# A change to a kernel

A Trainium2 kernel in raw Bass. Each change is traced through the code before it is run; then its result is given, and at the end why.

## The inputs

From the reference program:

~~~python
D_MODEL = 1024
BATCH = 1
SEQ = 256
DEPTH = 2
GRID_W = 64
CTX_LEN = 256
CHUNK = 128
A_GROUPS = 4
A_W = D_MODEL // 2
A_GROUP_DIM = A_W // A_GROUPS
B_HEAD_DIM = 64
B_W = D_MODEL // 2
B_HEADS = B_W // B_HEAD_DIM
WIN_H = 8
WIN_W = 16
MIX_IN = 2 * A_W + 3 * B_W
MIX_OUT = A_W + B_W
CONV_K = 31
CONV_W = D_MODEL
FFN = 4 * D_MODEL
N_EVEN = (DEPTH + 1) // 2
N_ODD = DEPTH // 2
EPS = 1e-6
NEG = -1e30
DEPTH_2 = 1
HEAD_DIM = 64
MOBA_HEADS = 8
DSA_HEADS = 8
N_HEADS = MOBA_HEADS + DSA_HEADS
MIX_WIDTH = N_HEADS * HEAD_DIM
MOBA_WIDTH = MOBA_HEADS * HEAD_DIM
DSA_WIDTH = DSA_HEADS * HEAD_DIM
MOBA_BLOCK = 256
MOBA_TOPK = 3
IDX_HEADS = 4
IDX_DIM = 64
DSA_TOPK_MAX = 256
N_BUCKETS = 32
MAX_DISTANCE = 4096
PEER_HEADS = 8
PEER_NKEYS = 128
PEER_EXPERTS = PEER_NKEYS * PEER_NKEYS
PEER_DKEY = 256
PEER_TOPK = 16
Q_CHUNK = 128
T_CHUNK = 128
PROJ_WIDTH = 3 * MOBA_WIDTH + 3 * DSA_WIDTH + IDX_HEADS * IDX_DIM + IDX_DIM + IDX_HEADS
_drawn_inputs = setup_inputs
def setup_inputs(seed=0):
    out = dict(first_inputs(seed))
    for name, value in second_inputs(seed + 1).items():
        if name != "x":
            out[name + "_2"] = value
    return out
def setup_inputs(seed=0):
    import zlib
    import numpy as np
    out = dict(_drawn_inputs(seed))
    spreads = {}
    factors = {'ln_v_g': 5.24,
     'b_sp': 2.967,
     'rpb': 8.0,
     'b_pw1': 8.0,
     'b_dw': 6.36,
     'ln_c_g': 4.646,
     'ln_c_b': 8.0,
     'b_pw2': 7.309,
     'b_ada_2': 3.113,
     'norm_attn_2': 6.692,
     'norm_ffn_2': 6.301,
     'norm_final_2': 2.798}
    for name, (base, spread) in spreads.items():
        noise = np.random.default_rng([zlib.crc32(name.encode()), seed]).standard_normal(out[name].shape)
        drawn = base * np.exp(spread * noise) if base else spread * noise
        out[name] = __import__('jax').numpy.asarray(drawn.astype(out[name].dtype))
    for name, factor in factors.items():
        out[name] = (out[name] * factor).astype(out[name].dtype)
    return out
~~~

## The kernel

This version passes the check below. Parts that the changes do not touch are left out, as marked.

~~~python
from contextlib import ExitStack
import concourse.bass as bass
from concourse import mybir
F32 = mybir.dt.float32
F32R = mybir.dt.float32r
U32 = mybir.dt.uint32
ALU = mybir.AluOpType
ACT = mybir.ActivationFunctionType
AX = mybir.AxisListType
NEG = -1e30
GONE = -3e38
EPS = 1e-6
SLOTS = 3
SPLITS = 3
COLS = [("c", 8), ("cc", 8), ("c2", 8), ("bm0", 48), ("bm1", 48), ("bm2", 48), ("ng", 32), ("lng", 4),
        ("bpw1", 16), ("wdw", 248), ("bdw", 8), ("lcg", 8), ("lcb", 8), ("bpw2", 8), ("na", 8), ("nf", 8), ("fg", 8)]
class Engine:
    def __init__(self, name, eng, sem):
        self.name, self.eng, self.sem, self.n, self.seen = name, eng, sem, 0, {}
    def wait(self, *marks):
        for m in marks:
            if m is None:
                continue
            if isinstance(m, list):
                self.wait(*m)
                continue
            key, sem, v = m
            if self.seen.get(key, 0) < v:
                self.eng.wait_ge(sem, v)
                self.seen[key] = v
    def did(self, ins):
        self.n += 1
        ins.then_inc(self.sem, 1)
        return (self.name, self.sem, self.n)
class Place:
    def __init__(self, ap, name=None, sem=None):
        self.ap, self.name, self.sem, self.n, self.free, self.here = ap, name, sem, 0, [], None
class Rota:
    def __init__(self, places):
        self.places, self.at = places, -1
    def next(self):
        self.at = (self.at + 1) % len(self.places)
        return self.places[self.at]
def program(nc, A, out):
    ctx = ExitStack()
    with ctx:
        def sb(name, shape, dt=F32):
            return ctx.enter_context(nc.sbuf_tensor(name, shape, dt))
        def sem(name):
            return ctx.enter_context(nc.semaphore(name))
        PE = Engine("pe", nc.tensor, sem("s_pe"))
        V = Engine("v", nc.vector, sem("s_v"))
        S = Engine("s", nc.scalar, sem("s_s"))
        G = Engine("g", nc.gpsimd, sem("s_g"))
        SP = Engine("sp", nc.sync, None)
        te, ve, se, ge = nc.tensor, nc.vector, nc.scalar, nc.gpsimd
# ... lines 57 to 59 left out
        HID = sb("HID", [128, 7168])
# ... lines 61 to 73 left out
        M = sb("M", [128, 4, 48])
# ... lines 75 to 80 left out
        def esb(name, shape, dt=F32):
            return early.enter_context(nc.sbuf_tensor(name, shape, dt))
        hH, hL = esb("hH", [128, 8, 256], F32R), esb("hL", [128, 8, 256], F32R)
        XB = esb("XB", [128, 4096], F32R)
        XH = XB[:, 0:2048].rearrange("p (k t) -> p k t", k=8)
        XL = XB[:, 2048:4096].rearrange("p (k t) -> p k t", k=8)
        WB = esb("WB", [128, SPLITS, 2, 1024], F32R)
        ring = esb("ring", [128, SLOTS, 4096])
        def f(ap):
            return ap.bitcast(F32)
        col, at = {}, 0
# ... lines 92 to 94 left out
        banks = [ctx.enter_context(nc.psum_tensor(f"ps{i}", [128, 512], F32)) for i in range(8)]
# ... lines 96 to 98 left out
        def bank():
            return (psum4 if use4[0] else psum6).next()
        OB = B8[6:]
        slots = Rota([Place(ring[:, i, :], f"slot{i}", sem(f"s_slot{i}")) for i in range(SLOTS)])
        n_once = [0]
        def once(dst, src, eng=SP, *marks):
            n_once[0] += 1
            s = sem(f"s_once{n_once[0]}")
            eng.wait(*marks)
            eng.eng.dma_start(dst, src).then_inc(s, 16)
            return (f"once{n_once[0]}", s, 16)
        def load(src):
            p = slots.next()
            SP.wait(*p.free)
            p.n += 16
            nc.sync.dma_start(p.ap, src).then_inc(p.sem, 16)
            p.here = (p.name, p.sem, p.n)
            p.free = []
            return p
# ... lines 118 to 144 left out
        plan = [(name, i, kind, u) for name, i, kind in plan for u in range(4)]
        splits = Rota([Place(WB[:, i, :, :]) for i in range(SPLITS)])
        ready, slot, pool_helps = [], [None], [True]
        def split_next():
            name, i, kind, u = plan.pop(0)
            if u == 0:
                slot[0] = load(A[name][i])
            w = slot[0]
            p = splits.next()
            if kind == "toks":
                src, shape = w.ap[:, 1024 * u:1024 * u + 1024], lambda x: x
            elif kind == "rows":
                src, shape = w.ap.rearrange("p (k c) -> p k c", k=8)[:, :, 128 * u:128 * u + 128], \
                    lambda x: x.rearrange("p (k c) -> p k c", k=8)
            else:
                src, shape = w.ap.rearrange("p (k c) -> p k c", k=4)[:, :, 256 * u:256 * u + 256], \
                    lambda x: x.rearrange("p (k c) -> p k c", k=4)
            hi, lo = p.ap[:, 0, :], p.ap[:, 1, :]
            S.wait(w.here, *p.free)
            t = S.did(se.activation(shape(hi), src, ACT.Copy))
            E = G if u == 3 and pool_helps[0] else V
            E.wait(w.here, t, *p.free)
            t = E.did(E.eng.tensor_tensor(shape(lo), src, f(shape(hi)), ALU.subtract))
            w.free.append(t)
            ready.append((name, u, hi, lo, t, p))
        def take(name):
            while len(ready) < SPLITS and plan:
                split_next()
            got = ready.pop(0)
            assert got[0] == name
            PE.wait(got[4])
            return got[2], got[3], got[5]
        for b in range(4):
            w = load(A["wm0"][b])
            p = bank()
            PE.wait(m_sc[0], m_sc[1], w.here, *p.free)
            for m in range(4):
                for kt in range(8):
                    mm = te.matmul(p.ap[:, 2 * m:2 * m + 2], w.ap[:, kt * 512 + m * 128:kt * 512 + m * 128 + 128],
                                   sc3[:, 0:2, kt], start=(kt == 0), stop=(kt == 7))
            t = PE.did(mm)
            w.free = [t]
            V.wait(t, m_cols)
            pv = p.ap[:, 0:8].rearrange("p (m c) -> p c m", c=2)
            t1 = V.did(ve.tensor_tensor(M[:, 0, 4 * b:4 * b + 4], pv[:, 0, :], col["bm0"][:, 4 * b:4 * b + 4], ALU.add))
            t2 = V.did(ve.tensor_tensor(M[:, 3, 4 * b:4 * b + 4], pv[:, 1, :], col["bm0"][:, 4 * b:4 * b + 4], ALU.add))
            p.free = [t1, t2]
            m_M0 = t2
        m_M = {}
        acc_free = [None, None]
        def mod_units():
            na = 0
            for layer, src, sci, cgs in ((0, "um0", 0, range(2, 6)), (1, "um1", 0, range(6)), (2, "um2", 2, range(6))):
                for ci, cg in enumerate(cgs):
                    a, na = na % 2, na + 1
                    for kp in range(2):
                        w = load(A[src][ci * 2 + kp])
                        V.wait(w.here, m_sc[sci])
                        for k4 in range(4):
                            kt = 4 * kp + k4
                            wk = w.ap[:, k4 * 1024:k4 * 1024 + 1024]
                            if kt == 0:
                                V.wait(acc_free[a])
                                t = V.did(ve.tensor_scalar(acc[:, a, :], wk, sc3[:, sci, 0:1], None, ALU.mult))
                            else:
                                V.wait(t)
                                t = V.did(ve.scalar_tensor_tensor(out=acc[:, a, :], in0=wk, scalar=sc3[:, sci, kt:kt + 1],
                                                                  in1=acc[:, a, :], op0=ALU.mult, op1=ALU.add))
                        w.free = [t]
                        if kp == 0:
                            yield
                    p = bank()
                    PE.wait(t, m_ones, *p.free)
                    for j in range(8):
                        mm = te.matmul(p.ap[:, j:j + 1], acc[:, a, j * 128:j * 128 + 128], ones[:, 0:1], start=True, stop=True)
                    t = PE.did(mm)
                    acc_free[a] = t
                    V.wait(t)
                    t = V.did(ve.tensor_tensor(M[:, layer, 8 * cg:8 * cg + 8], p.ap[:, 0:8],
                                               col[f"bm{layer}"][:, 8 * cg:8 * cg + 8], ALU.add))
                    p.free = [t]
                    m_M[(layer, cg)] = t
                    if layer == 2 and cg == 5:
                        for half in range(2):
                            c = slice(half * 512, half * 512 + 512)
                            p = bank()
                            PE.wait(m_ones, *p.free)
                            t = PE.did(te.matmul(p.ap[:, :], ones[:], acc[:, a, c], start=True, stop=True))
                            V.wait(t, m_g2b)
                            t = V.did(ve.tensor_tensor(g2row[:, c], p.ap[:, :], g2row[:, c], ALU.add))
                            p.free = [t]
                            m_g2row.append(t)
                    yield
        m_g2b = once(g2row[:], A["g2b"].partition_broadcast(128), S)
        m_g2row = []
        units = mod_units()
        def mods(n=1):
            for _ in range(n):
                next(units, None)
        nb = [0]
        def rstd(p, scale=1.0):
            i = nb[0] % 2
            nb[0] += 1
            r = rr[:, i, :]
            t = V.did(ve.tensor_scalar(r, p.ap[:, 0:256], scale, EPS, ALU.mult, ALU.add))
            p.free = [t]
            S.wait(t)
            t = S.did(se.activation(r, r, ACT.Sqrt))
            V.wait(t)
            t = V.did(ve.reciprocal(r, r))
            return r, t
        sq_free = []
        def moments(src, marks):
            p = bank()
            S.wait(sq_free)
            for kt in range(8):
                S.wait(marks[kt])
                t = S.did(se.activation(sq[:, kt, :], src[:, kt, :], ACT.Square))
                PE.wait(t, m_onesn, *(p.free if kt == 0 else []))
                mm = te.matmul(p.ap[:, 0:256], onesn[:], sq[:, kt, :], start=(kt == 0), stop=(kt == 7))
            V.wait(PE.did(mm))
            return p
        def norm(src, marks, a, m_a, b, m_b, hi, lo):
            r, t = rstd(moments(src, marks))
            V.wait(t, m_a)
            out_marks = []
            for kt in range(8):
                t = V.did(ve.scalar_tensor_tensor(out=sq[:, kt, :], in0=src[:, kt, :], scalar=a[:, kt:kt + 1],
                                                  in1=r, op0=ALU.mult, op1=ALU.mult))
                S.wait(t, m_b)
                t1 = S.did(se.activation(hi[:, kt, :], sq[:, kt, :], ACT.Identity, bias=b[:, kt:kt + 1]))
                V.wait(t1, t)
                out_marks.append(V.did(ve.scalar_tensor_tensor(out=lo[:, kt, :], in0=sq[:, kt, :], scalar=b[:, kt:kt + 1],
                                                               in1=f(hi[:, kt, :]), op0=ALU.add, op1=ALU.subtract)))
            sq_free[:] = [t1, out_marks[-1]]
            return out_marks
        def norm_plain(src, marks, a, dst):
            r, t = rstd(moments(src, marks))
            V.wait(t)
            return [V.did(ve.scalar_tensor_tensor(out=dst[:, kt, :], in0=src[:, kt, :], scalar=a[:, kt:kt + 1],
                                                  in1=r, op0=ALU.mult, op1=ALU.mult)) for kt in range(8)]
        na = [0]
        def affine(layer, half, g, mark):
            i = na[0] % 6
            na[0] += 1
            V.wait(mark)
            t = V.did(ve.scalar_tensor_tensor(out=ab[:, i, :], in0=M[:, layer, 24 * half + 8:24 * half + 16], scalar=1.0,
                                              in1=g, op0=ALU.add, op1=ALU.mult))
            return ab[:, i, :], t, M[:, layer, 24 * half:24 * half + 8]
        def rows_of(name, outs, tiles=4):
            for m in range(tiles):
                wh, wl, place = take(name)
                for hi, lo, marks, use in outs:
                    p = bank()
                    PE.wait(*p.free)
                    for kt in range(8):
                        PE.wait(marks[kt])
                        c = slice(kt * 128, kt * 128 + 128)
                        te.matmul(p.ap[:, 0:256], wh[:, c], hi[:, kt, :], start=(kt == 0), stop=False)
                        te.matmul(p.ap[:, 0:256], wh[:, c], lo[:, kt, :], start=False, stop=False)
                        mm = te.matmul(p.ap[:, 0:256], wl[:, c], hi[:, kt, :], start=False, stop=(kt == 7))
                    t = PE.did(mm)
                    place.free = [t]
                    p.free = [use(m, p.ap[:, 0:256], t)]
        def toks_of(name, outs):
            bk = [(o, j, bank()) for o in outs for j in range(2)]
            for u in range(4):
                wh, wl, place = take(name)
                for (hi, lo, marks, use), j, p in bk:
                    PE.wait(*(p.free if u == 0 else []))
                    for i in range(2):
                        kt = 2 * u + i
                        PE.wait(marks[kt])
                        c, r = slice(i * 512, i * 512 + 512), slice(j * 128, j * 128 + 128)
                        te.matmul(p.ap[:, :], hi[:, kt, r], wh[:, c], start=(kt == 0), stop=False)
                        te.matmul(p.ap[:, :], hi[:, kt, r], wl[:, c], start=False, stop=False)
                        mm = te.matmul(p.ap[:, :], lo[:, kt, r], wh[:, c], start=False, stop=(kt == 7))
                    t = PE.did(mm)
                    place.free = [t]
                    if u == 3:
                        p.free = [use(j, p.ap[:, :], t)]
        turn = [0]
        def copy(dst, src, t, scale=None):
            turn[0] += 1
            if turn[0] % 2:
                S.wait(t)
                return S.did(se.activation(dst, src, ACT.Copy))
            V.wait(t)
            return V.did(ve.tensor_copy(dst, src))
# ... lines 334 to 342 left out
        gsq = HID[:, 6144:6656]
        gm = HID[:, 6656:7168]
        gel = cT.rearrange("p k t -> p (k t)")[:, 0:1024].rearrange("p (j c) -> p j c", j=2)
        t_gel = [None, None]
        def use(j, ps, t):
            S.wait(t)
            t_gel[j] = S.did(se.activation(gel[:, j, :], ps, ACT.Gelu_apprx_tanh))
            return t_gel[j]
        toks_of("w_in", [(hH, hL, h_m, use)])
        mods()
        t_u = []
        def use(m, ps, t):
            S.wait(t)
            t_u.append(S.did(se.activation(uT[:, m, :], ps, ACT.Gelu_apprx_tanh)))
            return t_u[-1]
        rows_of("w_in", [(hH, hL, h_m, use)])
        mods()
        t_gn = []
        for j in range(2):
            gv = gel[:, j, :].rearrange("p (g c) -> p g c", g=4)
# ... lines 363 to 366 left out
            V.wait(V.did(ve.tensor_scalar(mu, mu, 1.0 / 128, None, ALU.mult)))
            V.wait(V.did(ve.tensor_tensor(gv, gv, mu.unsqueeze(2).broadcast_to([128, 4, 128]), ALU.subtract)))
            V.wait(V.did(ve.tensor_tensor(sv, gv, gv, ALU.mult)))
            V.wait(V.did(ve.tensor_reduce(var, sv, AX.X, ALU.add)))
# ... lines 371 to 378 left out
        def use(m, ps, t):
            t_q.append(copy(qT[:, m, :], ps, t))
            return t_q[-1]
        rows_of("w_in", [(hH, hL, h_m, use)])
        mods()
        t_k = []
        def keep(dst, marks, c=slice(0, 256)):
            def use(m, ps, t):
                marks.append(copy(dst[:, m, c], ps, t))
                return marks[-1]
            return use
        rows_of("w_in", [(hH, hL, h_m, keep(kT, t_k)), (XH, XL, hc_m, keep(kT, t_k, slice(256, 512)))])
        mods()
        t_v = []
        toks_of("w_in", [(hH, hL, h_m, keep(vN[:, 0:2, :], t_v, slice(0, 512))),
                         (XH, XL, hc_m, keep(vN[:, 2:4, :], t_v, slice(0, 512)))])
        mods()
        def to_cat(base, n, src, t):
            c = slice(n * 128, n * 128 + 128)
            s3 = src.rearrange("p (g c) -> p g c", g=4)
            S.wait(t)
            t = S.did(se.activation(XH[:, base:base + 4, c], s3, ACT.Copy))
            V.wait(t)
            t = V.did(ve.tensor_tensor(XL[:, base:base + 4, c], s3, f(XH[:, base:base + 4, c]), ALU.subtract))
            V.wait(t)
            return t
        t_cat = []
        for n in range(2):
# ... lines 407 to 417 left out
            p.free = [t1]
            V.wait(t1)
            t = V.did(ve.tensor_tensor(gm.rearrange("p (g c) -> p g c", g=4), gsq.rearrange("p (g c) -> p g c", g=4),
                                       uT[:, :, n * 128:n * 128 + 128], ALU.mult))
            t = to_cat(0, n, gm, t)
        t_cat.append(t)
        def attend(units, keys, q_of, k_of, v_of, score, base, marks):
            st, done = {}, []
            PE.wait(m_id, marks)
            def head(i):
# ... lines 428 to 433 left out
                prev = st.get(i - 2)
                V.wait(t, prev and prev["t_tr"])
                S.wait(t, prev and prev["t_tr"])
                ts = score(n, h, p.ap, Pb)
                p.free = list(ts)
# ... lines 439 to 444 left out
            def turned(i):
# ... lines 446 to 453 left out
                eng = V if i % 2 else S
                eng.wait(t, st[i - 2]["t_o"] if i >= 2 else None)
                if i % 2:
                    t = V.did(ve.tensor_copy(PT2[:, i % 2, 0:nk], p.ap[:, 0:nk]))
# ... lines 458 to 461 left out
            def summed(i):
                n, h = units[i]
                nj = keys(n) // 128
                o = OB[n]
                PE.wait(st[i]["t_pt"], *(o.free if h == 0 else []))
                for j in range(nj):
                    mm = te.matmul(o.ap[:, h * 64:h * 64 + 64], PT2[:, i % 2, j * 128:j * 128 + 128], v_of(h, j),
# ... lines 469 to 471 left out
                if h == 7:
                    V.wait(t, st[i]["t_p"], done)
                    t1 = V.did(ve.reciprocal(sums[:, 8 * n:8 * n + 8], sums[:, 8 * n:8 * n + 8]))
                    V.wait(t1)
                    t1 = V.did(ve.tensor_tensor(On[:].rearrange("p (h d) -> p h d", h=8), o.ap.rearrange("p (h d) -> p h d", h=8),
                                                sums[:, 8 * n:8 * n + 8].unsqueeze(2).broadcast_to([128, 8, 64]), ALU.mult))
                    o.free = [t1]
                    p = bank()
                    PE.wait(t1, *p.free)
                    for j in range(4):
                        mm = te.transpose(p.ap[:, j * 128:j * 128 + 128], On[:, j * 128:j * 128 + 128], ident[:])
# ... lines 483 to 495 left out
        def score(n, h, ps, Pb):
            t2 = S.did(se.activation(Pb[:, 256:512], ps[:, 256:512], ACT.Copy, scale=0.125))
            V.wait(t2)
            t1 = V.did(ve.scalar_tensor_tensor(out=Pb[:, 0:256], in0=ps[:, 0:256], scalar=0.125, in1=bv[:, h, n, :],
                                               op0=ALU.mult, op1=ALU.add))
            return [t1, t2]
# ... lines 502 to 508 left out
        def residual(kt0, gate, m_g):
            def use(m, ps, t):
                kt = kt0 + m
                V.wait(t, m_g, x_m[kt])
                x_m[kt] = V.did(ve.scalar_tensor_tensor(out=xT[:, kt, :], in0=ps, scalar=gate[:, kt:kt + 1],
                                                        in1=xT[:, kt, :], op0=ALU.mult, op1=ALU.add))
                return x_m[kt]
            return use
        for b in range(2):
            rows_of("w_out", [(XH, XL, [t_cat] * 8, residual(4 * b, M[:, 0, 16:24], m_M[(0, 2)]))])
            mods()
        mods()
        relu = HID[:, 0:2048].rearrange("p (b m t) -> p b m t", b=2, m=4)
        def mlp(layer, g, w1, w2):
            a, t_a, b = affine(layer, 1, g, [m_M[(layer, 3)], m_M[(layer, 4)]])
            h_m = norm(xT, x_m, a, t_a, b, m_M[(layer, 3)], hH, hL)
            use4[0] = True
            t_h = {}
            last = residual(0, M[:, layer, 40:48], None)
            down_done = {}
            def down(s):
                hi = XB[:, 2048 * (s % 2):2048 * (s % 2) + 1024].rearrange("p (m t) -> p m t", m=4)
                lo = XB[:, 2048 * (s % 2) + 1024:2048 * (s % 2) + 2048].rearrange("p (m t) -> p m t", m=4)
                for u in range(4):
                    wh, wl, place = take(w2)
                    o = B8[4 + u]
                    for i in range(2):
                        out_ = o.ap[:, 256 * i:256 * i + 256]
                        if s == 0 and i == 0:
                            PE.wait(*o.free)
                        for k in range(4):
                            PE.wait(t_h[(s, k)])
                            c = slice(k * 256 + i * 128, k * 256 + i * 128 + 128)
                            te.matmul(out_, wh[:, c], hi[:, k, :], start=(s == 0 and i == 0 and k == 0), stop=False,
                                      skip_group_check=True)
                            te.matmul(out_, wh[:, c], lo[:, k, :], start=False, stop=False, skip_group_check=True)
                            mm = te.matmul(out_, wl[:, c], hi[:, k, :], start=False, stop=(s == 7 and k == 3),
                                           skip_group_check=True)
                    t = PE.did(mm)
                    place.free = [t]
                    down_done[s] = t
                    if s == 7:
                        V.wait(m_M[(layer, 5)])
                        for i in range(2):
                            o.free = [last(2 * u + i, o.ap[:, 256 * i:256 * i + 256], t)]
            for s in range(8):
                hi = XB[:, 2048 * (s % 2):2048 * (s % 2) + 1024].rearrange("p (m t) -> p m t", m=4)
                lo = XB[:, 2048 * (s % 2) + 1024:2048 * (s % 2) + 2048].rearrange("p (m t) -> p m t", m=4)
                def use(m, ps, t):
                    r = relu[:, s % 2, m, :]
                    S.wait(t, down_done.get(s - 2), t_h.get((s - 2, m)))
                    t_ps = S.did(se.activation(r, ps, ACT.Relu))
                    G.wait(t_ps)
                    t = G.did(ge.tensor_tensor(r, r, r, ALU.mult))
                    S.wait(t)
                    t = S.did(se.activation(hi[:, m, :], r, ACT.Copy))
                    V.wait(t)
                    t_h[(s, m)] = V.did(ve.tensor_tensor(lo[:, m, :], r, f(hi[:, m, :]), ALU.subtract))
                    return t_ps
                rows_of(w1, [(hH, hL, h_m, use)])
                mods()
                if s:
                    down(s - 1)
                if s % 2:
                    mods()
            down(7)
            use4[0] = False
        mlp(0, col["ng"][:, 8:16], "ff1_0", "ff2_0")
        m_bias2 = once(bias[:], A["bias2"], SP, ("v", V.sem, t_attn1))
        a, t_a, b = affine(1, 0, col["ng"][:, 16:24], [m_M[(1, 1)]])
        h_m = norm(xT, x_m, a, t_a, b, m_M[(1, 0)], hH, hL)
        yp = HID[:, 0:8 * 288].rearrange("p (k t) -> p k t", k=8)
# ... lines 581 to 584 left out
        t_pad = [V.did(ve.memset(yp[:, :, 0:15], 0.0)), V.did(ve.memset(yp[:, :, 271:286], 0.0))]
        V.wait(m_M[(1, 2)])
        t_gb = V.did(ve.tensor_tensor(ab[:, 4, :], M[:, 1, 16:24], col["bpw2"], ALU.mult))
        y_m = [None] * 8
        g_m = [None] * 8
        wdw = col["wdw"].rearrange("p (k c) -> p k c", k=31)
        pool_helps[0] = False
        ON_V, ON_POOL, ON_PE = (0, 1, 2, 4, 5), (3,), (6, 7)
        def conv_v():
            for kt in ON_V:
                V.wait(g_m[kt])
                t = V.did(ve.tensor_scalar(yc[:, kt, :], yp[:, kt, 0:256], wdw[:, 0, kt:kt + 1], col["bdw"][:, kt:kt + 1],
                                           ALU.mult, ALU.add))
                yield kt
                for k in range(1, 31):
                    V.wait(t)
                    t = V.did(ve.scalar_tensor_tensor(out=yc[:, kt, :], in0=yp[:, kt, k:k + 256], scalar=wdw[:, k, kt:kt + 1],
                                                      in1=yc[:, kt, :], op0=ALU.mult, op1=ALU.add))
                    if k == 30:
                        y_m[kt] = t
                    yield kt
        taps = conv_v()
        v_at = [0]
        def pump(n):
            for _ in range(n):
                if v_at[0] < 31 * len(ON_V) and g_m[ON_V[v_at[0] // 31]] is not None:
                    next(taps)
                    v_at[0] += 1
        def conv_pool(kt):
            G.wait(g_m[kt])
            G.wait(G.did(ge.tensor_scalar(yc[:, kt, :], yp[:, kt, 0:256], wdw[:, 0, kt:kt + 1], col["bdw"][:, kt:kt + 1],
                                          ALU.mult, ALU.add)))
            for k in range(1, 31):
                G.wait(G.did(ge.tensor_scalar(ctmp, yp[:, kt, k:k + 256], wdw[:, k, kt:kt + 1], None, ALU.mult)))
                t = G.did(ge.tensor_tensor(yc[:, kt, :], yc[:, kt, :], ctmp, ALU.add))
                G.wait(t)
            y_m[kt] = t
        taken = [0]
        def use(m, ps, t):
            i = taken[0]
            taken[0] += 1
            kt = i // 2
            if i % 2 == 0:
                S.wait(t, g_m[kt - 4] if kt >= 4 else None)
                g_m[kt] = None
                sig[kt] = S.did(se.activation(sg[:, kt % 4, :], ps, ACT.Sigmoid, bias=col["bpw1"][:, 8 + kt:9 + kt]))
                pump(8)
                return sig[kt]
            V.wait(t, sig[kt], t_pad)
            t = V.did(ve.scalar_tensor_tensor(out=yp[:, kt, 15:271], in0=ps, scalar=col["bpw1"][:, kt:kt + 1],
                                              in1=sg[:, kt % 4, :], op0=ALU.add, op1=ALU.mult))
            g_m[kt] = t
            if kt in ON_POOL:
                conv_pool(kt)
            pump(8)
            return t
# ... lines 641 to 646 left out
        for kt in ON_PE:
# ... lines 648 to 660 left out
        pool_helps[0] = True
        p = bank()
        order = sorted(range(8), key=lambda k: (k in ON_PE, k in ON_V, k))
        for i, kt in enumerate(order):
            PE.wait(y_m[kt], *(p.free if i == 0 else []))
            mm = te.matmul(p.ap[:, 0:256], onesn[:], yc[:, kt, :], start=(i == 0), stop=(i == 7))
        V.wait(PE.did(mm), y_m)
        for kt in range(8):
            y_m[kt] = V.did(ve.tensor_tensor(yc[:, kt, :], yc[:, kt, :], p.ap[:, 0:256], ALU.subtract))
        p.free = [y_m[7]]
        r, t = rstd(moments(yc, y_m))
        V.wait(t, y_m)
        for kt in range(8):
            y_m[kt] = V.did(ve.scalar_tensor_tensor(out=yc[:, kt, :], in0=yc[:, kt, :], scalar=col["lcg"][:, kt:kt + 1], in1=r,
                                                    op0=ALU.mult, op1=ALU.mult))
        for kt in range(8):
# ... lines 677 to 684 left out
            def use(m, ps, t):
                kt = 4 * b + m
                S.wait(t, t_gb)
                t = S.did(se.activation(tmp[:, kt, :], ps, ACT.Identity, bias=ab[:, 4, kt:kt + 1], scale=M[:, 1, 16 + kt:17 + kt]))
                V.wait(t, x_m[kt])
                x_m[kt] = V.did(ve.tensor_tensor(xT[:, kt, :], xT[:, kt, :], tmp[:, kt, :], ALU.add))
                return t
            rows_of("pw2", [(XH, XL, y_m, use)])
        mlp(1, col["ng"][:, 24:32], "ff1_1", "ff2_1")
        mods(40)
        x_m = norm_plain(xT, x_m, col["fg"], xT)
        a, t_a, b = affine(2, 0, col["na"], [m_M[(2, 1)]])
        h_m = norm(xT, x_m, a, t_a, b, m_M[(2, 0)], hH, hL)
        parts = [HID[:, 1024 * i:1024 * i + 1024] for i in range(6)]
# ... lines 699 to 710 left out
        def use(m, ps, t):
            if m < 2:
                t_iq.append(copy(iq[:, m, :], ps, t))
                return t_iq[-1]
            S.wait(t)
            t1 = S.did(se.activation(sq[:, 0, :], ps, ACT.Square))
            t2 = S.did(se.activation(ik, ps, ACT.Copy))
            t_iq.append(t2)
            q = bank()
            PE.wait(t1, *q.free)
            V.wait(PE.did(te.matmul(q.ap[:, 0:256], onesn[:], sq[:, 0, :], start=True, stop=True)))
            r, t = rstd(q, 8.0)
            V.wait(t, t2)
            t_iq.append(V.did(ve.tensor_tensor(ik, ik, r, ALU.mult)))
            return t2
# ... lines 726 to 769 left out
        for dst, marks, kind in ((mq, t_m, rows_of), (mk, t_m, rows_of), (mv, t_m, toks_of),
                                 (dq, t_d, rows_of), (dk, t_d, rows_of), (dv, t_d, toks_of)):
# ... lines 772 to 774 left out
        def score(n, h, ps, Pb):
            nk = 128 * (n + 1)
            return [V.did(ve.scalar_tensor_tensor(out=Pb, in0=ps[:, 0:nk], scalar=0.125, in1=b2[:, h, 256 - nk:256],
                                                  op0=ALU.mult, op1=ALU.add))]
# ... lines 779 to 784 left out
        def score(n, h, ps, Pb):
            nk = 128 * (n + 1)
            V.wait(V.did(ve.scalar_tensor_tensor(out=Pb, in0=ps[:, 0:nk], scalar=0.125, in1=b2[:, 8 + h, 256 - nk:256],
                                                 op0=ALU.mult, op1=ALU.add)))
            return [V.did(ve.tensor_tensor(Pb, Pb, pen[:, n, 0:nk], ALU.add))]
# ... lines 790 to 805 left out
            def use(m, ps, t):
                t_pq.append(copy(pq[:, 4 * s + m, :], ps, t))
                return t_pq[-1]
# ... lines 809 to 878 left out
        def scores(n):
# ... lines 880 to 891 left out
            return ts
        def best16(vals, idx, src, work):
            V.wait(V.did(ve.max(vals[:, 0:8], src)))
            V.did(ve.max_index(idx[:, 0:8], vals[:, 0:8], src))
            V.wait(V.did(ve.match_replace(work, vals[:, 0:8], src, GONE)))
            V.wait(V.did(ve.max(vals[:, 8:16], work)))
            t = V.did(ve.max_index(idx[:, 8:16], vals[:, 8:16], work))
            V.wait(t)
            return t
# ... lines 901 to 931 left out
        LOT = 2
        def gather(n, h, k0):
            got = []
            G.wait(t_eu[(n, h)])
            for k in range(k0, k0 + LOT):
                r = rows.next()
                G.wait(*r.free)
                r.n += 16
                nc.gpsimd.indirect_dma_start(r.ap, None, A["uv"], bass.IndirectOffsetOnAxis(ap=eu[:, h, k:k + 1], axis=0))\
                    .then_inc(r.sem, 16)
                r.here = (r.name, r.sem, r.n)
                got.append(r)
            return got
        def dot(n, h, k0, got):
            V.wait(t_nat)
            for i, r in enumerate(got):
                V.wait(r.here)
                t = V.did(ve.tensor_tensor_reduce(r.ap[:, 0:1024], r.ap[:, 0:1024], hN[:, n, :], 1.0, 0.0, ALU.mult, ALU.add,
                                                  dots[:, h, k0 + i:k0 + i + 1]))
            t_gath[h] = t
            S.wait(t)
            t = S.did(se.activation(dots[:, h, k0:k0 + LOT], dots[:, h, k0:k0 + LOT], ACT.Gelu))
            return t
# ... lines 955 to 994 left out
        def behind():
            n, h, k0, got, t = pending.pop(0)
            t = mix(n, h, k0, got, t)
            if h == 7 and k0 == 16 - LOT:
                fin.append(finish(n, t))
        queue = []
# ... lines 1001 to 1019 left out
def kernel(**inputs):
# ... lines 1021 to 1023 left out
    x = {k: np.asarray(v) for k, v in inputs.items()}
    def column(v):
        return v.reshape(-1, 128).T
    def tiled(w, c=512):
        k, n = w.shape
        return np.ascontiguousarray(w.reshape(k // 128, 128, n // c, c).transpose(2, 1, 0, 3).reshape(n // c, 128, k // 128 * c))
    def units(w):
        return np.ascontiguousarray(w.reshape(2, 4, 128, 6, 1024).transpose(3, 0, 2, 1, 4).reshape(12, 128, 4096))
    def channels(v):
        return np.ascontiguousarray(v[0].T.reshape(8, 128, 256).transpose(1, 0, 2))
    arr = {}
    arr["cols"] = np.ascontiguousarray(np.concatenate([
# ... lines 1036 to 1040 left out
    arr["xT"] = channels(x["x"])
    arr["cxT"] = channels(x["ctx"])
    arr["wm0"] = tiled(x["w_mod"][0][:, 0:2048])
    arr["um0"] = units(x["w_mod"][0])[4:]
    arr["um1"] = units(x["w_mod"][1])
    arr["um2"] = units(x["w_ada_2"][0])
    arr["g2b"] = np.ascontiguousarray(x["b_ada_2"][0, 5120:6144])
    arr["w_in"] = tiled(x["w_in"][0])
    arr["wspT"] = np.ascontiguousarray(x["w_sp"][0].transpose(2, 0, 1).reshape(128, 512))
    arr["bsp"] = np.ascontiguousarray(x["b_sp"][0].reshape(512))
    arr["w_out"] = tiled(x["w_out"][0])
    for i in range(2):
        arr[f"ff1_{i}"] = tiled(x["w_ff1"][i])
        arr[f"ff2_{i}"] = np.ascontiguousarray(x["w_ff2"][i].reshape(8, 4, 128, 1024).transpose(0, 2, 1, 3).reshape(8, 128, 4096))
    w = x["w_pw1"][0].reshape(1024, 2, 8, 128)[:, ::-1]
    arr["pw1"] = tiled(w.transpose(0, 2, 1, 3).reshape(1024, 2048))
    arr["pw2"] = tiled(x["w_pw2"][0])
    w = x["w_in_2"][0]
    arr["w_in2"] = tiled(np.concatenate([w[:, 0:3328], w[:, 3328:3392], w[:, 3328:3392], w[:, 3392:3396],
                                         np.zeros((1024, 124), w.dtype)], axis=1))
    arr["w_out2"] = tiled(x["w_out_2"][0])
    arr["wq"] = tiled(x["peer_wq_2"][0])
    arr["subT"] = np.ascontiguousarray(x["peer_subkeys_2"][0].reshape(16, 128, 128).transpose(2, 0, 1).reshape(128, 2048))
    arr["uv"] = np.concatenate([x["peer_u_2"][0], x["peer_v_2"][0]], axis=1)
# ... lines 1065 to 1069 left out
    lo = np.clip(qc - 8, 0, 48)
# ... lines 1071 to 1079 left out
    aps = {k: nc.dram_tensor(f"in_{k}", v.shape, mybir.dt.from_np(v.dtype), kind="ExternalInput").ap() for k, v in arr.items()}
    out = nc.dram_tensor("out_0", (1, 256, 1024), F32, kind="ExternalOutput").ap()
# ... lines 1082 to 1085 left out
~~~

## The check

Each version is built for the chip and then run in the instruction-level simulator with its race detector on. The run must end, and the outputs must be finite and agree with the reference within bounds. A version can fail by a data race, a semaphore race, a deadlock, NaN or inf, wrong values, a read of memory that it has not written, or a refusal by the build. The simulator fills memory that was never written with NaN and refuses most reads of bytes that still belong to an earlier tile.

## Change 1, to the kernel above

~~~diff
--- before.py
+++ after.py
@@ -10,7 +10,7 @@
 NEG = -1e30
 GONE = -3e38
 EPS = 1e-6
-SLOTS = 3
+SLOTS = 6
 SPLITS = 3
 COLS = [("c", 8), ("cc", 8), ("c2", 8), ("bm0", 48), ("bm1", 48), ("bm2", 48), ("ng", 32), ("lng", 4),
         ("bpw1", 16), ("wdw", 248), ("bdw", 8), ("lcg", 8), ("lcb", 8), ("bpw2", 8), ("na", 8), ("nf", 8), ("fg", 8)]
@@ -85,7 +85,7 @@
         XH = XB[:, 0:2048].rearrange("p (k t) -> p k t", k=8)
         XL = XB[:, 2048:4096].rearrange("p (k t) -> p k t", k=8)
         WB = esb("WB", [128, SPLITS, 2, 1024], F32R)
-        ring = esb("ring", [128, SLOTS, 4096])
+        ring = esb("ring", [128, SLOTS, 2048])
         def f(ap):
             return ap.bitcast(F32)
         col, at = {}, 0
@@ -145,24 +145,26 @@
         plan = [(name, i, kind, u) for name, i, kind in plan for u in range(4)]
         splits = Rota([Place(WB[:, i, :, :]) for i in range(SPLITS)])
         ready, slot, pool_helps = [], [None], [True]
+        rate = [0, 0]
         def split_next():
             name, i, kind, u = plan.pop(0)
-            if u == 0:
-                slot[0] = load(A[name][i])
+            if u % 2 == 0:
+                slot[0] = load(A[name][2 * i + u // 2])
             w = slot[0]
+            v = u % 2
             p = splits.next()
             if kind == "toks":
-                src, shape = w.ap[:, 1024 * u:1024 * u + 1024], lambda x: x
+                src, shape = w.ap[:, 1024 * v:1024 * v + 1024], lambda x: x
             elif kind == "rows":
-                src, shape = w.ap.rearrange("p (k c) -> p k c", k=8)[:, :, 128 * u:128 * u + 128], \
+                src, shape = w.ap.rearrange("p (k c) -> p k c", k=8)[:, :, 128 * v:128 * v + 128], \
                     lambda x: x.rearrange("p (k c) -> p k c", k=8)
             else:
-                src, shape = w.ap.rearrange("p (k c) -> p k c", k=4)[:, :, 256 * u:256 * u + 256], \
+                src, shape = w.ap.rearrange("p (k c) -> p k c", k=4)[:, :, 256 * v:256 * v + 256], \
                     lambda x: x.rearrange("p (k c) -> p k c", k=4)
             hi, lo = p.ap[:, 0, :], p.ap[:, 1, :]
             S.wait(w.here, *p.free)
             t = S.did(se.activation(shape(hi), src, ACT.Copy))
-            E = G if u == 3 and pool_helps[0] else V
+            E = G if pool_helps[0] and (u == 3 or (kind == "down" and u == 1)) else V
             E.wait(w.here, t, *p.free)
             t = E.did(E.eng.tensor_tensor(shape(lo), src, f(shape(hi)), ALU.subtract))
             w.free.append(t)
@@ -172,22 +174,26 @@
                 split_next()
             got = ready.pop(0)
             assert got[0] == name
+            rate[1] += rate[0]
+            while rate[1] >= 1:
+                rate[1] -= 1
+                mods()
             PE.wait(got[4])
             return got[2], got[3], got[5]
-        for b in range(4):
+        for b in range(8):
             w = load(A["wm0"][b])
             p = bank()
             PE.wait(m_sc[0], m_sc[1], w.here, *p.free)
-            for m in range(4):
+            for m in range(2):
                 for kt in range(8):
-                    mm = te.matmul(p.ap[:, 2 * m:2 * m + 2], w.ap[:, kt * 512 + m * 128:kt * 512 + m * 128 + 128],
+                    mm = te.matmul(p.ap[:, 2 * m:2 * m + 2], w.ap[:, kt * 256 + m * 128:kt * 256 + m * 128 + 128],
                                    sc3[:, 0:2, kt], start=(kt == 0), stop=(kt == 7))
             t = PE.did(mm)
             w.free = [t]
             V.wait(t, m_cols)
-            pv = p.ap[:, 0:8].rearrange("p (m c) -> p c m", c=2)
-            t1 = V.did(ve.tensor_tensor(M[:, 0, 4 * b:4 * b + 4], pv[:, 0, :], col["bm0"][:, 4 * b:4 * b + 4], ALU.add))
-            t2 = V.did(ve.tensor_tensor(M[:, 3, 4 * b:4 * b + 4], pv[:, 1, :], col["bm0"][:, 4 * b:4 * b + 4], ALU.add))
+            pv = p.ap[:, 0:4].rearrange("p (m c) -> p c m", c=2)
+            t1 = V.did(ve.tensor_tensor(M[:, 0, 2 * b:2 * b + 2], pv[:, 0, :], col["bm0"][:, 2 * b:2 * b + 2], ALU.add))
+            t2 = V.did(ve.tensor_tensor(M[:, 3, 2 * b:2 * b + 2], pv[:, 1, :], col["bm0"][:, 2 * b:2 * b + 2], ALU.add))
             p.free = [t1, t2]
             m_M0 = t2
         m_M = {}
@@ -197,11 +203,11 @@
             for layer, src, sci, cgs in ((0, "um0", 0, range(2, 6)), (1, "um1", 0, range(6)), (2, "um2", 2, range(6))):
                 for ci, cg in enumerate(cgs):
                     a, na = na % 2, na + 1
-                    for kp in range(2):
-                        w = load(A[src][ci * 2 + kp])
+                    for kp in range(4):
+                        w = load(A[src][ci * 4 + kp])
                         V.wait(w.here, m_sc[sci])
-                        for k4 in range(4):
-                            kt = 4 * kp + k4
+                        for k4 in range(2):
+                            kt = 2 * kp + k4
                             wk = w.ap[:, k4 * 1024:k4 * 1024 + 1024]
                             if kt == 0:
                                 V.wait(acc_free[a])
@@ -210,9 +216,10 @@
                                 V.wait(t)
                                 t = V.did(ve.scalar_tensor_tensor(out=acc[:, a, :], in0=wk, scalar=sc3[:, sci, kt:kt + 1],
                                                                   in1=acc[:, a, :], op0=ALU.mult, op1=ALU.add))
-                        w.free = [t]
-                        if kp == 0:
-                            yield
+                            if k4 == 1:
+                                w.free = [t]
+                            if kt < 7:
+                                yield
                     p = bank()
                     PE.wait(t, m_ones, *p.free)
                     for j in range(8):
@@ -343,20 +350,19 @@
         gsq = HID[:, 6144:6656]
         gm = HID[:, 6656:7168]
         gel = cT.rearrange("p k t -> p (k t)")[:, 0:1024].rearrange("p (j c) -> p j c", j=2)
+        rate[0] = 2
         t_gel = [None, None]
         def use(j, ps, t):
             S.wait(t)
             t_gel[j] = S.did(se.activation(gel[:, j, :], ps, ACT.Gelu_apprx_tanh))
             return t_gel[j]
         toks_of("w_in", [(hH, hL, h_m, use)])
-        mods()
         t_u = []
         def use(m, ps, t):
             S.wait(t)
             t_u.append(S.did(se.activation(uT[:, m, :], ps, ACT.Gelu_apprx_tanh)))
             return t_u[-1]
         rows_of("w_in", [(hH, hL, h_m, use)])
-        mods()
         t_gn = []
         for j in range(2):
             gv = gel[:, j, :].rearrange("p (g c) -> p g c", g=4)
@@ -380,7 +386,6 @@
             t_q.append(copy(qT[:, m, :], ps, t))
             return t_q[-1]
         rows_of("w_in", [(hH, hL, h_m, use)])
-        mods()
         t_k = []
         def keep(dst, marks, c=slice(0, 256)):
             def use(m, ps, t):
@@ -388,11 +393,9 @@
                 return marks[-1]
             return use
         rows_of("w_in", [(hH, hL, h_m, keep(kT, t_k)), (XH, XL, hc_m, keep(kT, t_k, slice(256, 512)))])
-        mods()
         t_v = []
         toks_of("w_in", [(hH, hL, h_m, keep(vN[:, 0:2, :], t_v, slice(0, 512))),
                          (XH, XL, hc_m, keep(vN[:, 2:4, :], t_v, slice(0, 512)))])
-        mods()
         def to_cat(base, n, src, t):
             c = slice(n * 128, n * 128 + 128)
             s3 = src.rearrange("p (g c) -> p g c", g=4)
@@ -514,23 +517,34 @@
                                                         in1=xT[:, kt, :], op0=ALU.mult, op1=ALU.add))
                 return x_m[kt]
             return use
+        while (0, 2) not in m_M:
+            mods()
         for b in range(2):
             rows_of("w_out", [(XH, XL, [t_cat] * 8, residual(4 * b, M[:, 0, 16:24], m_M[(0, 2)]))])
-            mods()
-        mods()
         relu = HID[:, 0:2048].rearrange("p (b m t) -> p b m t", b=2, m=4)
         def mlp(layer, g, w1, w2):
             a, t_a, b = affine(layer, 1, g, [m_M[(layer, 3)], m_M[(layer, 4)]])
             h_m = norm(xT, x_m, a, t_a, b, m_M[(layer, 3)], hH, hL)
             use4[0] = True
+            rate[0] = 0.9
             t_h = {}
+            tails = []
             last = residual(0, M[:, layer, 40:48], None)
             down_done = {}
+            def tail():
+                if tails:
+                    s, m, hi, lo, r, t = tails.pop(0)
+                    S.wait(t)
+                    t = S.did(se.activation(hi[:, m, :], r, ACT.Copy))
+                    V.wait(t)
+                    t_h[(s, m)] = V.did(ve.tensor_tensor(lo[:, m, :], r, f(hi[:, m, :]), ALU.subtract))
             def down(s):
                 hi = XB[:, 2048 * (s % 2):2048 * (s % 2) + 1024].rearrange("p (m t) -> p m t", m=4)
                 lo = XB[:, 2048 * (s % 2) + 1024:2048 * (s % 2) + 2048].rearrange("p (m t) -> p m t", m=4)
                 for u in range(4):
                     wh, wl, place = take(w2)
+                    if u == 0:
+                        tail()
                     o = B8[4 + u]
                     for i in range(2):
                         out_ = o.ap[:, 256 * i:256 * i + 256]
@@ -560,19 +574,17 @@
                     t_ps = S.did(se.activation(r, ps, ACT.Relu))
                     G.wait(t_ps)
                     t = G.did(ge.tensor_tensor(r, r, r, ALU.mult))
-                    S.wait(t)
-                    t = S.did(se.activation(hi[:, m, :], r, ACT.Copy))
-                    V.wait(t)
-                    t_h[(s, m)] = V.did(ve.tensor_tensor(lo[:, m, :], r, f(hi[:, m, :]), ALU.subtract))
+                    tail()
+                    tails.append((s, m, hi, lo, r, t))
                     return t_ps
                 rows_of(w1, [(hH, hL, h_m, use)])
-                mods()
                 if s:
                     down(s - 1)
-                if s % 2:
-                    mods()
             down(7)
             use4[0] = False
+            rate[0] = 0
+        while (0, 4) not in m_M:
+            mods()
         mlp(0, col["ng"][:, 8:16], "ff1_0", "ff2_0")
         m_bias2 = once(bias[:], A["bias2"], SP, ("v", V.sem, t_attn1))
         a, t_a, b = affine(1, 0, col["ng"][:, 16:24], [m_M[(1, 1)]])
@@ -589,6 +601,7 @@
         g_m = [None] * 8
         wdw = col["wdw"].rearrange("p (k c) -> p k c", k=31)
         pool_helps[0] = False
+        rate[0] = 0
         ON_V, ON_POOL, ON_PE = (0, 1, 2, 4, 5), (3,), (6, 7)
         def conv_v():
             for kt in ON_V:
@@ -690,8 +703,10 @@
                 x_m[kt] = V.did(ve.tensor_tensor(xT[:, kt, :], xT[:, kt, :], tmp[:, kt, :], ALU.add))
                 return t
             rows_of("pw2", [(XH, XL, y_m, use)])
+        while (1, 4) not in m_M:
+            mods()
         mlp(1, col["ng"][:, 24:32], "ff1_1", "ff2_1")
-        mods(40)
+        mods(400)
         x_m = norm_plain(xT, x_m, col["fg"], xT)
         a, t_a, b = affine(2, 0, col["na"], [m_M[(2, 1)]])
         h_m = norm(xT, x_m, a, t_a, b, m_M[(2, 0)], hH, hL)
@@ -1024,11 +1039,15 @@
     x = {k: np.asarray(v) for k, v in inputs.items()}
     def column(v):
         return v.reshape(-1, 128).T
-    def tiled(w, c=512):
+    def streamed(w):
+        n = w.shape[1] // 512
+        return np.ascontiguousarray(w.reshape(4, 2, 128, n, 512).transpose(3, 0, 2, 1, 4).reshape(4 * n, 128, 1024)
+                                    .reshape(n, 2, 2, 128, 1024).transpose(0, 1, 3, 2, 4).reshape(2 * n, 128, 2048))
+    def tiled(w, c=256):
         k, n = w.shape
         return np.ascontiguousarray(w.reshape(k // 128, 128, n // c, c).transpose(2, 1, 0, 3).reshape(n // c, 128, k // 128 * c))
     def units(w):
-        return np.ascontiguousarray(w.reshape(2, 4, 128, 6, 1024).transpose(3, 0, 2, 1, 4).reshape(12, 128, 4096))
+        return np.ascontiguousarray(w.reshape(4, 2, 128, 6, 1024).transpose(3, 0, 2, 1, 4).reshape(24, 128, 2048))
     def channels(v):
         return np.ascontiguousarray(v[0].T.reshape(8, 128, 256).transpose(1, 0, 2))
     arr = {}
@@ -1041,23 +1060,25 @@
     arr["xT"] = channels(x["x"])
     arr["cxT"] = channels(x["ctx"])
     arr["wm0"] = tiled(x["w_mod"][0][:, 0:2048])
-    arr["um0"] = units(x["w_mod"][0])[4:]
+    arr["um0"] = units(x["w_mod"][0])[8:]
     arr["um1"] = units(x["w_mod"][1])
     arr["um2"] = units(x["w_ada_2"][0])
     arr["g2b"] = np.ascontiguousarray(x["b_ada_2"][0, 5120:6144])
-    arr["w_in"] = tiled(x["w_in"][0])
+    def blocks(w, kinds):
+        return np.concatenate([(tiled if k == "r" else streamed)(w[:, 512 * i:512 * i + 512]) for i, k in enumerate(kinds)])
+    arr["w_in"] = blocks(x["w_in"][0], "rtrrt")
     arr["wspT"] = np.ascontiguousarray(x["w_sp"][0].transpose(2, 0, 1).reshape(128, 512))
     arr["bsp"] = np.ascontiguousarray(x["b_sp"][0].reshape(512))
     arr["w_out"] = tiled(x["w_out"][0])
     for i in range(2):
         arr[f"ff1_{i}"] = tiled(x["w_ff1"][i])
-        arr[f"ff2_{i}"] = np.ascontiguousarray(x["w_ff2"][i].reshape(8, 4, 128, 1024).transpose(0, 2, 1, 3).reshape(8, 128, 4096))
+        arr[f"ff2_{i}"] = np.ascontiguousarray(x["w_ff2"][i].reshape(8, 4, 128, 2, 512).transpose(0, 3, 2, 1, 4).reshape(16, 128, 2048))
     w = x["w_pw1"][0].reshape(1024, 2, 8, 128)[:, ::-1]
     arr["pw1"] = tiled(w.transpose(0, 2, 1, 3).reshape(1024, 2048))
     arr["pw2"] = tiled(x["w_pw2"][0])
     w = x["w_in_2"][0]
-    arr["w_in2"] = tiled(np.concatenate([w[:, 0:3328], w[:, 3328:3392], w[:, 3328:3392], w[:, 3392:3396],
-                                         np.zeros((1024, 124), w.dtype)], axis=1))
+    arr["w_in2"] = blocks(np.concatenate([w[:, 0:3328], w[:, 3328:3392], w[:, 3328:3392], w[:, 3392:3396],
+                                         np.zeros((1024, 124), w.dtype)], axis=1), "rrtrrtr")
     arr["w_out2"] = tiled(x["w_out_2"][0])
     arr["wq"] = tiled(x["peer_wq_2"][0])
     arr["subT"] = np.ascontiguousarray(x["peer_subkeys_2"][0].reshape(16, 128, 128).transpose(2, 0, 1).reshape(128, 2048))
~~~

### Trace

Step 1. Hunks in order.
- `SLOTS` 3 to 6 and ring rows 4096 to 2048: same bytes, three more `s_slot` semaphores.
- `split_next` loads half blocks `2 * i + u // 2`; Pool also takes "down" u == 1.
- `take` now steps `mods()` by `rate`.
- The wm0 loop runs 8 blocks of 256 columns, PSUM columns 0:4.
- `mod_units` loads four slots of two k-tiles per unit, yields after every kt < 7, and sets `w.free` only at k4 == 1.
- Fixed `mods()` calls go; `rate[0] = 2`, then 0.9 in `mlp`, then 0; `while` guards and `mods(400)` are added.
- `mlp` defers the hi/lo writes through `tails`.
- Host packing: `streamed`, `tiled` with c=256, `units`, `blocks`, ff2.

Step 2. Does the packing match the reads? Rows: `tiled` gives [n/256, 128, 8*256], and the read is `k=8` with `128 * v`, so half u//2, tile v. Toks: `streamed` ends as (n, u//2, p, u%2, 1024), with each 1024 holding two k-tiles of 512; the read is `1024 * v`. Down: (s, half, p, k, 512), read with `k=4` and `256 * v`. The w_in2 width is 3456 + 4 + 124 = 3584, seven blocks for "rrtrrtr". `units(...)[8:]` drops cg 0 and 1 at four loads each, matching `ci * 4 + kp`. The `plan` entries are left out; the printed uses agree with the kinds.

Step 3. wm0: b = 7 writes M columns 14:16 and m = 0, 1 fill PSUM columns 0:4, which `pv` reads. That covers the same 16 columns as before.

Step 4. Can `tails` leave a `t_h` key missing? At s = 0, `use` for m = 1, 2, 3 pops (0,0), (0,1), (0,2). At s = 1, m = 0 pops (0,3). `down(0)` at u = 0 pops (1,3) and reads t_h[(0,k)], all present. At s = 7, `down(6)` pops (7,3), so `down(7)` finds every key. The relu row waits on `t_h.get((s - 2, m))`, set long before. Closed.

Step 5. Do banks held by `toks_of` clash with `bank()` inside `mods()`? The widest case holds four of six while four takes step eight mods. A unit ends once in eight steps and asks for one bank, the fifth. No wrap.

Step 6. Can a split's slot be reused between its two halves? Splits run two ahead of takes, so at each group of four takes the split count is even and the next u reloads. Inside a group at most two mods fall between halves, far from six loads. The added `while` loops and `mods(400)` sit at such boundaries.

Step 7. Can a unit's slot be reused between its two k-tiles? `load` does `SP.wait(*p.free)` and then `p.free = []`. The unit restores a mark only by `if k4 == 1: w.free = [t]`, yet `if kt < 7: yield` also leaves the generator suspended after k4 == 0. While suspended there, the slot's free list is empty though its data is still needed. The old code yielded only after `w.free = [t]`. What matters is whether six loads pass during such a pause.

Step 8. Count the steps. Each unit has eight yields: seven for kt 0..6 and one at the end. The w_in takes number 20, at rate 2: 40 steps. The `(0, 2)` guard is already met at step 8. w_out: 8 takes, 16 steps, total 56, seven whole units, and `rate[1]` is 0. The `(0, 4)` guard is met. `mlp(0)`: 8*4 takes of ff1 and 8*4 of ff2, 64 in all; 64 * 0.9 = 57.6, so 57 steps, the last on take 64 (63 * 0.9 = 56.7). Total 113. Layers 0 and 1 use 32 + 48 = 80; 33 remain, four units of layer 2 plus one step. So the generator stops in cg 4 after kt = 0, k4 = 0, with its slot held. Then `rate[0] = 0`.

Step 9. Loads after that. Call the held load H. On take 64 the split runs first, so pw1 half 0 is H-1. pw1 halves 1 to 7 are H+1 to H+7. With six slots, H+6 (pw1 half 6) lands in H's slot. pw2 gives H+8 to H+11, and ff1_1 half 0 is H+12, in that slot again.

Step 10. Is H+6 ordered after the kt = 0 read by some other wait? On SP, H+1 to H+5 wait on marks of slots H-5 to H-1. The newest is H-1's: splits u = 0, 1 of kind "rows", both on Vector, issued before the kt = 0 `tensor_scalar` in program order. A wait on those marks does not cover that read. H+6 itself waits on an empty list. The only other printed SP wait here, the bias2 `once`, waits on `t_attn1`, an earlier Vector mark. Nothing on SP waits for H to land either. The Trainium skill states that two DMAs, even through one engine, are not ordered without a completion semaphore wait, so the write of H+6 is unordered with both the write of H and the Vector read of H's first half.

Step 11. What follows? H and H+6 also raise the same `s_slot` semaphore unordered, so the wait for H can be met partly by H+6. Take 1 of `mlp(1)` steps the generator (0.6 + 0.9 = 1.5), and kt = 1 reads a slot that now holds ff1_1 half 0: wrong modulation for layer 2, cg 4, even if timing were kind.

Step 12. Ranking: the unordered overwrite at H+6 comes first and stands on every schedule, since no wait exists; the shared semaphore count goes with it, and the finite wrong modulation shows only later. The forecast is a data race on the ring slot held across `yield`.

Verdict before the run: it fails with a data race (chance of passing: 4 in 100).

### Result

The version failed with a data race.

~~~text
RaceCondition: Single-core race (core 0)
WRITE(ring) without proper synchronization with prior op READ(ring) which is DVE instruction #391, but this WRITE is only synchronized with DVE instructions through #390. The current op is SDMA packets on HWDGE queue of SP (qSPDynamicHW) engines 0,1,2,3,4,5,6,7,8,9,10,11,12,13,14,15 (#119 on engine 0).
Prior Instruction I-4847 : DVE TensorScalarPtr wait:S[s_slot3]>=304 out=[dt.float32@acc_set:[[2048, 128], [1, 1024]]] in=[dt.float32@ring_set+6144:[[12288, 128], [1, 1024]], dt.float32@sc3_set+16:[[32, 128], [1, 1]]] op0=AluOpType.mult reverse0=False op1=AluOpType.bypass reverse1=False apply_transpose=False is_tensor_scalar_addr=False is_scalar_tensor_tensor=False is_tensor_tensor_scan=False negate_second_output=False  update:S[s_v]++1
Current Instruction I-5576 :  SP DMACopy out=[dt.float32@ring_set+6144:[[12288, 128], [1, 2048]]] in=[dt.float32@in_pw1_set+1572864:[[2048, 128], [1, 2048]]] queue=qSPDynamicHW mode=Copy oob_is_err=True cce_op=AluOpType.bypass single_packet=False ant_dge_precooked=True  update:S[s_slot3]+=16
~~~

## Trying a fix

Steps 7 to 10 found it: ring offset 6144 is slot 3, source offset 1572864 is pw1 half 6, H+6; its DMA is ordered only through DVE #390, while the kt = 0 read is #391. A repair must keep a half-read slot from crossing `yield`; one more mark alone leaves kt = 1 exposed.

~~~diff
--- before.py
+++ after.py
@@ -219,5 +219,5 @@
                             if k4 == 1:
                                 w.free = [t]
-                            if kt < 7:
+                            if k4 == 1 and kt < 7:
                                 yield
                     p = bank()
@@ -351,5 +351,5 @@
         gm = HID[:, 6656:7168]
         gel = cT.rearrange("p k t -> p (k t)")[:, 0:1024].rearrange("p (j c) -> p j c", j=2)
-        rate[0] = 2
+        rate[0] = 1
         t_gel = [None, None]
         def use(j, ps, t):
@@ -527,5 +527,5 @@
             h_m = norm(xT, x_m, a, t_a, b, m_M[(layer, 3)], hH, hL)
             use4[0] = True
-            rate[0] = 0.9
+            rate[0] = 0.45
             t_h = {}
             tails = []
~~~

Every yield now follows both reads and `w.free = [t]`, so any later load of that slot waits for them. A unit has four steps; halved rates keep the old pace: 20 + 8 + 28 = 56 steps before the convolution, exactly 14 units, so every guard and `m_M` key is still met. `toks_of` still meets one unit end per four takes. The remaining risk is a fault hidden behind this one, in `tails` or the left-out `plan` lines. Chance of passing: 88 in 100.

The patched version passed the check.

The run passed, so the patch cures the fault: each yield now follows both reads and the mark. It was not run on a chip.

"A repair must keep a half-read slot from crossing `yield`" is too strong: a pause is harmless while fewer than six loads pass. One finishing step at `mlp`'s `rate[0] = 0` is another place to mend. The patch gives up single-k-tile steps; no run tested the halved rates alone. By the code they too would leave no slot half read before the convolution: 20 + 8 + 28 = 56 steps of the old eight-step unit are seven whole units. So the pass alone does not tell the two edits apart. The message and the code name the pause, and only the changed yield keeps it out at every rate.

## Why change 1 failed

A write must be synchronized with the prior read of its bytes: that rule is the message's. Before the change every yield between a unit's loads came after `w.free = [t]`, so the next load into the slot waited for its last read.

A chip would be harmed. By the code the resumed `kt` = 1 would multiply bytes that pw1, then ff1_1, had overwritten (not run). The Trainium skill's DMA page also states that one queue or engine does not make a later DMA wait for an earlier DMA's write to land; a wait on the earlier DMA's completion semaphore does.

The trace in hindsight. Steps 7 to 10 decided it; the message bears out the last ordered Vector instruction and the slot.

Step 9 has one false detail: "On take 64 the split runs first, so pw1 half 0 is H-1". Splits run two ahead, so half 0 is loaded on take 63, and take 64 splits its `u` = 1 without a load. H-1 still holds, because the step on take 63 ends a unit and loads nothing.

Step 2 rests on the left-out `plan` entries. Step 11's shared semaphore count and overwritten `kt` = 1 were not shown by the run, which stopped at the race; the patched version removes both by yielding only after a slot's second k-tile.

To carry over. When a generator that shares a buffer ring gains a yield point, check at each yield whether the mark of the slot's last read is already recorded. Where it is not, count the loads that others make during the longest pause, above all where its driver's rate drops to zero: the slot must not come round again in that time.
